# A change to a kernel

A Trainium2 kernel in Tile. Each change is traced through the code before it is run; then its result is given, and at the end why.

## The inputs

From the reference program:

~~~python
D_MODEL = 2048
BATCH = 1
SEQ = 256
DEPTH = 1
CHUNK = 64
Q_BLOCK = 128
D_PLE = 256
EPS = 1e-6
POOL_WIDTH = D_MODEL // 2
POOL_WINDOWS = (2, 4, 8, 16)
POOL_GROUPS = len(POOL_WINDOWS)
POOL_GROUP_WIDTH = POOL_WIDTH // POOL_GROUPS
V_HEAD = 128
MLA_HEADS = (D_MODEL // 2) // V_HEAD
MLA_WIDTH = MLA_HEADS * V_HEAD
QK_NOPE = 128
QK_ROPE = 64
QK_HEAD = QK_NOPE + QK_ROPE
Q_LORA = 512
KV_LORA = 512
ROPE_THETA = 10000.0
MIX_WIDTH = POOL_WIDTH + MLA_WIDTH
IN_COLS = POOL_WIDTH + Q_LORA + KV_LORA + QK_ROPE
PEER_HEADS = 8
PEER_NKEYS = 128
PEER_EXPERTS = PEER_NKEYS * PEER_NKEYS
PEER_DKEY = 256
PEER_HALF = PEER_DKEY // 2
PEER_TOPK = 16
PEER_TOK_BLOCK = 128
N_ATT_HEADS = 8
HEAD_DIM = 128
ATT_WIDTH = N_ATT_HEADS * HEAD_DIM
MOBA_BLOCK = 256
MOBA_TOPK = 3
Q_CHUNK = 128
N_SGU_GROUPS = 8
SGU_GROUP_DIM = 128
SGU_WIDTH = N_SGU_GROUPS * SGU_GROUP_DIM
SGU_CHUNK = 128
IN_WIDTH = 4 * ATT_WIDTH + 3 * SGU_WIDTH + 2 * D_MODEL
NEG_INF = -1e30
def setup_inputs(seed=0):
    out = dict(first_inputs(seed))
    for name, value in second_inputs(seed + 1).items():
        if name != "x":
            out[name + "_2"] = value
    return out
def setup_inputs(seed=0):
    import zlib
    import numpy as np
    out = dict(_drawn_inputs(seed))
    spreads = {}
    factors = {'mix_norm_gain': 3.028,
     'q_lat_gain': 8.0,
     'kv_lat_gain': 6.671,
     'q_norm_gain': 8.0,
     'k_norm_gain': 7.377,
     'ple_norm_gain': 193.078,
     'norm_g_2': 8.0,
     'q_norm_g_2': 34.932,
     'k_norm_g_2': 90.876,
     'sgu_norm_g_2': 24.292,
     'b_spatial_2': 9.861,
     'ffn_norm_gain': 4.114}
    for name, (base, spread) in spreads.items():
        noise = np.random.default_rng([zlib.crc32(name.encode()), seed]).standard_normal(out[name].shape)
        drawn = base * np.exp(spread * noise) if base else spread * noise
        out[name] = __import__('jax').numpy.asarray(drawn.astype(out[name].dtype))
    for name, factor in factors.items():
        out[name] = (out[name] * factor).astype(out[name].dtype)
    return out
~~~

## The kernel

This version passes the check below. Parts that the changes do not touch are left out, as marked.

~~~python
import math
from contextlib import ExitStack
import numpy as np
import concourse.bass as bass
import concourse.tile as tile
from concourse import mybir
from concourse._compat import with_exitstack
from concourse.masks import make_identity
F32 = mybir.dt.float32
F32R = mybir.dt.float32r
BF16 = mybir.dt.bfloat16
I32 = mybir.dt.int32
U32 = mybir.dt.uint32
AF = mybir.ActivationFunctionType
OP = mybir.AluOpType
AX = mybir.AxisListType.X
EPS = 1e-6
GC1 = math.sqrt(2.0 / math.pi)
GC3 = GC1 * 0.044715
NEG = -3.0e38
FH = 64
class Background:
    def __init__(self):
        self.gens, self.credit = [], 0.0
    def add(self, g):
        self.gens.append(g)
    def one(self):
        if not self.gens:
            return 0.0
        try:
            c = next(self.gens[0])
            return 1.0 if c is None else c
        except StopIteration:
            self.gens.pop(0)
            return 0.0
    def run(self, budget):
        self.credit = min(self.credit, 0.0) + budget
        while self.credit > 0 and self.gens:
            self.credit -= self.one()
    def drain(self):
        while self.gens:
            self.one()
        self.credit = 0.0
class Stream:
    def __init__(self):
        self.steps, self.ip, self.im = [], 0, 0
    def prep(self):
        while self.ip < len(self.steps) and self.ip <= self.im + self.steps[self.ip].la:
            if sum(s.nw for s in self.steps[self.im:self.ip + 1]) > 8:
                break
            self.steps[self.ip].prep()
            self.ip += 1
    def adv(self, n, bg=None, budget=1.0):
        for _ in range(n):
            self.prep()
            self.steps[self.im].mm()
            self.im += 1
            if bg is not None:
                bg.run(budget)
def pipelined(stages, n, cost):
    for i in range(n + len(stages) - 1):
        for s in reversed(range(len(stages))):
            if 0 <= i - s < n:
                stages[s](i - s)
        yield cost
@with_exitstack
def tile_kernel(ctx: ExitStack, tc: tile.TileContext, A, out, dbg=None):
    nc = tc.nc
    V, S, T, G, SP = nc.vector, nc.scalar, nc.tensor, nc.gpsimd, nc.sync
    PS = bass.MemoryType.PSUM
    dbg = dbg or {}
    const = ctx.enter_context(tc.tile_pool(name="const", bufs=1))
    wp = ctx.enter_context(tc.tile_pool(name="wp", bufs=1))
    xp = ctx.enter_context(tc.tile_pool(name="xp", bufs=1))
    psp = ctx.enter_context(tc.tile_pool(name="psp", bufs=4, space=PS))
    ctx.enter_context(tc.manual_schedule())
    def raw_tile():
        return wp.tile([128, 2048], F32, tag="raw", name="raw", bufs=3)
    def wh_tile():
        return wp.tile([128, 512], F32R, tag="wh", name="wh", bufs=8)
    def wl_tile():
        return wp.tile([128, 512], F32R, tag="wl", name="wl", bufs=8)
    def bank(tag):
        return psp.tile([128, 512], F32, tag=tag, name=tag)
    def dump(name, ap):
        if name in dbg:
            SP.dma_start(dbg[name], ap)
    def split(hi, lo, src):
        S.activation(hi, src, AF.Copy)
        V.tensor_tensor(lo, src, hi.bitcast(F32), op=OP.subtract)
    def split_scaled(hi, lo, src, col):
        S.activation(hi, src, AF.Copy, scale=col)
        V.scalar_tensor_tensor(lo, src, col, hi.bitcast(F32), op0=OP.mult, op1=OP.subtract)
    def rsqrt(y, m, n):
        ti = const.tile([128, 16], I32, tag="rs_i", name="rs_i", bufs=2)
        b = const.tile([128, 16], F32, tag="rs_b", name="rs_b", bufs=2)
        ti, b = ti[:, :n], b[:, :n]
        V.tensor_scalar(ti, m.bitcast(I32), 1, None, op0=OP.logical_shift_right)
        V.tensor_scalar(y.bitcast(I32), ti, -1.0, 1597463007.0, op0=OP.mult, op1=OP.add)
        for _ in range(3):
            V.scalar_tensor_tensor(b, y, -0.5, m, op0=OP.mult, op1=OP.mult)
            V.tensor_tensor(b, b, y, op=OP.mult)
            V.scalar_tensor_tensor(y, b, 1.5, y, op0=OP.add, op1=OP.mult)
    def rms_r(y, ssq, n, inv):
        m = const.tile([128, 16], F32, tag="rs_m", name="rs_m", bufs=2)[:, :n]
        V.tensor_scalar(m, ssq, inv, EPS, op0=OP.mult, op1=OP.add)
        rsqrt(y, m, n)
    h = const.tile([128, 2, 2048], F32, name="h")
    ident = const.tile([128, 128], F32, name="ident")
    make_identity(nc, ident)
    gc = const.tile([128, 92], F32, name="gc")
    gst = const.tile([16, 128], F32, name="gst")
    S.dma_start(gst, A["mix_norm_gain"][0].rearrange("(k p) -> k p", p=128))
    for c in range(4):
        S.dma_start(h[:, :, c * 512:(c + 1) * 512],
                    A["x"][0, :, c * 512:(c + 1) * 512].rearrange("(b p) c -> p b c", p=128))
    pt = bank("ms")
    T.transpose(pt[:, :16], gst, ident[:16, :16])
    S.activation(gc[:, :16], pt[:, :16], AF.Copy)
    cols = {"mix": 0}
    def gains_gen():
        g2t = const.tile([76, 128], F32, name="gst2")
        r0 = 0
        for name, ap, n in (
            ("ffn", A["ffn_norm_gain"][0].rearrange("(k p) -> k p", p=128), 16),
            ("ple", A["ple_norm_gain"][0].rearrange("(k p) -> k p", p=128), 16),
            ("n2", A["norm_g_2"][0].rearrange("(k p) -> k p", p=128), 16),
            ("pool", A["pool_scale"][0].rearrange("(k p) -> k p", p=128), 8),
            ("qlat", A["q_lat_gain"][0].rearrange("(k p) -> k p", p=128), 4),
            ("kvlat", A["kv_lat_gain"][0].rearrange("(k p) -> k p", p=128), 4),
            ("gq", A["q_norm_gain"][0:1, 0:128], 1),
            ("gk", A["k_norm_gain"][0:1, 0:128], 1),
            ("gq2", A["q_norm_g_2"][0:1], 1),
            ("gk2", A["k_norm_g_2"][0:1], 1),
            ("bs", A["b_spatial_2"][0], 8),
        ):
            G.dma_start(g2t[r0:r0 + n, :], ap)
            cols[name] = 16 + r0
            r0 += n
        for _ in range(6):
            yield 1.5
        pt = bank("ms")
        T.transpose(pt[:, :76], g2t, ident[:76, :76])
        S.activation(gc[:, 16:92], pt[:, :76], AF.Copy)
        yield 0.3
    def gcol(name, k=0):
        return gc[:, cols[name] + k:cols[name] + k + 1]
    def bcast(ap, n):
        return bass.AP(tensor=ap.tensor, offset=ap.offset, ap=[[0, 128], [1, n]])
    junk = const.tile([128, 512], BF16, name="junk")
    strm = Stream()
    bg = Background()
    class GStep:
        def __init__(self, g, k):
            self.g, self.k = g, k
            self.la = 3
            self.nw = len(g.chunks)
        def prep(self):
            g, k = self.g, self.k
            if k % g.kper == 0:
                n = min(g.kper, g.nk - k)
                raw = raw_tile()[:, :n * g.ncols].rearrange("p (k c) -> p k c", k=n)
                src = g.W[(g.k0 + k) * 128:(g.k0 + k + n) * 128, g.col0:g.col0 + g.ncols]
                SP.dma_start(raw, src.rearrange("(k p) c -> p k c", p=128))
                g.raw = raw
            raw = g.raw[:, k % g.kper, :]
            self.w = []
            for c0, sz in g.chunks:
                hi, lo = wh_tile()[:, :sz], wl_tile()[:, :sz]
                split(hi, lo, raw[:, c0:c0 + sz])
                self.w.append((hi, lo))
        def mm(self):
            g, k = self.g, self.k
            if k == 0:
                g.acc = [[bank(g.tags[c]) for c in range(len(g.chunks))] for tb in range(2)]
            first, last = k == 0, k == g.nk - 1
            for tb in range(2):
                xh, xl = g.lhs(k, tb)
                for c, (c0, sz) in enumerate(g.chunks):
                    hi, lo = self.w[c]
                    o = g.acc[tb][c][:, :sz]
                    T.matmul(o, xh, hi, start=first, stop=False)
# ... lines 183 to 193 left out
    def gemm(W, nk, col0, chunks, lhs, evac, k0=0, kper=2, tags=("acc", "acc", "ms"), after=None):
        g = Group()
        g.W, g.nk, g.col0, g.chunks, g.lhs, g.evac, g.k0, g.kper, g.tags, g.after = (
            W, nk, col0, chunks, lhs, evac, k0, kper, tags, after)
        g.ncols = sum(s for _, s in chunks)
        for k in range(nk):
            strm.steps.append(GStep(g, k))
    xt = {}
    def new_xt():
        xt["h"] = xp.tile([128, 16, 256], F32R, tag="xh", name="xh")
        xt["l"] = xp.tile([128, 16, 256], F32R, tag="xl", name="xl")
    def lhs_pair(hi, lo):
        return lambda k, tb: (hi()[:, k, tb * 128:(tb + 1) * 128], lo()[:, k, tb * 128:(tb + 1) * 128])
    lhs_x = lhs_pair(lambda: xt["h"], lambda: xt["l"])
    def transposed(src, col, hi, lo, j, n=2):
        pt = bank("ms")
        for kk in range(n):
            for tb in range(2):
                k = n * j + kk
                T.transpose(pt[:, kk * 256 + tb * 128:kk * 256 + (tb + 1) * 128],
                            src[:, tb, k * 128:(k + 1) * 128], ident)
        for kk in range(n):
            k = n * j + kk
            split_scaled(hi[:, k, :], lo[:, k, :], pt[:, kk * 256:(kk + 1) * 256], col(k))
    def xt_gen(gname, j0, j1):
        for j in range(j0, j1):
            transposed(h, lambda k: gcol(gname, k), xt["h"], xt["l"], j)
            yield
    def flat(t):
        return t.rearrange("p a b -> p (a b)")
    def small(name, n):
        return const.tile([128, n], F32, name=name)
    ssp = {n: const.tile([128, 2, 4], F32, name=f"ss_{n}") for n in ("mix", "ffn", "ple", "n2")}
    rr = {n: small(f"r_{n}", 2) for n in ("mix", "ffn", "ple", "n2")}
    def square_part(name, tb, c0):
        S.activation(junk, h[:, tb, c0:c0 + 512], AF.Square, accum_out=ssp[name][:, tb, c0 // 512:c0 // 512 + 1])
    def finish_r(name):
        ss = const.tile([128, 2], F32, tag="ss2", name="ss2", bufs=2)
        V.tensor_reduce(ss, ssp[name], AX, OP.add)
        rms_r(rr[name], ss, 2, 1.0 / 2048)
    pending = {n: [] for n in ssp}
    def squares_gen(name, after=None):
        while pending[name]:
            square_part(name, *pending[name].pop(0))
            yield 0.6
        if after:
            finish_r(name)
            after()
            yield 1.5
    def nothing():
        pass
    p1 = ExitStack()
    mx = p1.enter_context(tc.tile_pool(name="mx", bufs=1))
    def m8(shape, dt=F32, name="m8"):
        return mx.tile(shape, dt, tag="m8", name=name, bufs=7)
    lat = m8([128, 2, 1024], name="lat")
    krope = mx.tile([128, 2, 64], F32, name="krope")
    xpool = m8([128, 2, 1024], name="xpool")
    band = m8([128, 4, 384], name="band")
    r_lat = mx.tile([128, 4], F32, name="r_lat")
    L = {}
    tabs = {n: mx.tile([128, 2, 64], F32, name=n) for n in ("qc", "qs", "kc", "ks")}
    def ev_lat(tb, c0, sz, ps):
        r = rr["mix"][:, tb:tb + 1]
        n = min(sz, 1024 - c0)
        S.activation(lat[:, tb, c0:c0 + n], ps[:, :n], AF.Copy, scale=r)
        if n < sz:
            S.activation(krope[:, tb], ps[:, n:sz], AF.Copy, scale=r)
    def ev_pool(tb, c0, sz, ps):
        S.activation(xpool[:, tb, c0:c0 + sz], ps, AF.Copy, scale=rr["mix"][:, tb:tb + 1])
    def ev_q(i):
        def f(tb, c0, sz, ps):
            S.activation(L["q"][tb].rearrange("p h d -> p (h d)")[:, 768 * i + c0:768 * i + c0 + sz], ps, AF.Copy,
                         scale=r_lat[:, tb:tb + 1])
        return f
    def ev_kv(base):
        def f(tb, c0, sz, ps):
            S.activation(L["kv"][:, tb].rearrange("p h d -> p (h d)")[:, base + c0:base + c0 + sz], ps, AF.Copy,
                         scale=r_lat[:, 2 + tb:3 + tb])
        return f
    def ev_h(base, ss=None):
        def f(tb, c0, sz, ps):
            d = h[:, tb, base + c0:base + c0 + sz]
            V.tensor_tensor(d, ps, d, op=OP.add)
            if ss:
                pending[ss].append((tb, base + c0))
        return f
    gemm(A["w_in"][0], 16, 1024, [(0, 384), (384, 352), (736, 352)], lhs_x, ev_lat, kper=1)
    C512 = [(0, 512)]
    def ev_pool_at(base):
        return lambda tb, c0, sz, ps: ev_pool(tb, base + c0, sz, ps)
    gemm(A["w_in"][0], 16, 0, C512, lhs_x, ev_pool_at(0), kper=4)
    lhs_cq = lhs_pair(lambda: L["cq"][:, 0], lambda: L["cq"][:, 1])
    lhs_ck = lhs_pair(lambda: L["ck"][:, 0], lambda: L["ck"][:, 1])
    for i in range(2):
        gemm(A["w_uq"][0], 4, 768 * i, [(0, 384), (384, 384)], lhs_cq, ev_q(i))
    for i in range(2):
        gemm(A["w_ukv"][0], 4, 1024 * i, C1024, lhs_ck, ev_kv(1024 * i))
    gemm(A["w_in"][0], 16, 512, C512, lhs_x, ev_pool_at(512), kper=4)
    for i in range(2):
        gemm(A["w_out"][0], 8, 1024 * i, C1024, lhs_pair(lambda: L["yph"], lambda: L["ypl"]), ev_h(1024 * i))
    ot = {}
    for i in range(2):
        gemm(A["w_out"][0], 8, 1024 * i, C1024, lhs_pair(lambda: ot["h"], lambda: ot["l"]),
             ev_h(1024 * i, "ffn"), k0=8)
    def ev_pq(i):
        def f(tb, c0, sz, ps):
            if i:
                S.activation(pq2[i][:, tb, c0:c0 + sz], ps, AF.Copy)
            else:
                S.activation(pq2[i][:, tb, c0:c0 + sz], ps, AF.Copy, scale=rr["ffn"][:, tb:tb + 1])
        return f
    for i in range(2):
        gemm(A["w_pq"][0], 16, 1024 * i, C1024, lhs_x, ev_pq(i))
    new_xt()
    strm.prep()
    bg.add(xt_gen("mix", 0, 8))
    bg.one()
    bg.one()
    def setup_gen():
        rg = mx.tile([128, 2, 64], F32, name="rg")
        G.dma_start(rg[:, 0], bcast(A["q_norm_gain"][0, 128:192], 64))
        G.dma_start(rg[:, 1], bcast(A["k_norm_gain"][0, 128:192], 64))
        posi = mx.tile([128, 2], I32, name="posi")
        G.dma_start(posi, A["positions"][0].rearrange("(b p) -> p b", p=128))
        inv = mx.tile([128, 32], F32, name="inv")
        for i in range(32):
            G.memset(inv[:, i:i + 1], float(np.float32(10000.0 ** (-(2 * i) / 64.0))))
        scr = m8([128, 4, 384], name="scr")
        dlt, rec, ge, eq = scr[:, 0], scr[:, 1], scr[:, 2], scr[:, 3]
        G.iota(dlt[:, 0:256], pattern=[[1, 256]], base=0, channel_multiplier=-1,
               allow_small_or_imprecise_dtypes=True)
        G.iota(dlt[:, 256:384], pattern=[[1, 128]], base=0, channel_multiplier=-1,
               allow_small_or_imprecise_dtypes=True)
        G.memset(rec[:, 16:384], 1.0 / 16)
        G.iota(rec[:, 0:16], pattern=[[1, 16]], base=1, channel_multiplier=0,
               allow_small_or_imprecise_dtypes=True)
        yield 1.0
        posf = mx.tile([128, 2], F32, name="posf")
        V.tensor_copy(posf, posi)
        ang = mx.tile([128, 2, 32], F32, name="ang")
        for tb in range(2):
            V.tensor_scalar(ang[:, tb], inv, posf[:, tb:tb + 1], None, op0=OP.mult)
        yield 0.5
        MAGIC = 12582912.0
        C1 = 6.28125
        C2 = float(np.float32(np.round((2 * math.pi - C1) * 2.0 ** 21) / 2.0 ** 21))
        C3 = float(np.float32(2 * math.pi - C1 - C2))
        trig = mx.tile([128, 2, 2, 32], F32, name="trig")
        kk = mx.tile([128, 2, 32], F32, name="kk")
        for j, sh in ((0, 0.25), (1, 0.0)):
            V.tensor_scalar(kk, ang, 1.0 / (2 * math.pi), sh, op0=OP.mult, op1=OP.add)
            V.tensor_scalar(kk, kk, MAGIC, None, op0=OP.add)
            V.tensor_scalar(kk, kk, MAGIC, None, op0=OP.subtract)
            yield 0.5
            r = trig[:, j]
            V.scalar_tensor_tensor(r, kk, -C1, ang, op0=OP.mult, op1=OP.add)
            V.scalar_tensor_tensor(r, kk, -C2, r, op0=OP.mult, op1=OP.add)
            V.scalar_tensor_tensor(r, kk, -C3, r, op0=OP.mult, op1=OP.add)
            if j == 0:
                V.tensor_scalar(r, r, math.pi / 2, None, op0=OP.add)
            V.tensor_scalar(r, r, 3.1415925, -3.1415925, op0=OP.min, op1=OP.max)
            yield 0.8
        yield 3.0
        S.activation(trig, trig, AF.Sin)
        yield 3.0
        for gi, (cn, sn) in enumerate((("qc", "qs"), ("kc", "ks"))):
            for j, n in ((0, cn), (1, sn)):
                V.tensor_tensor(tabs[n].rearrange("p b (u i) -> p b u i", u=2),
                                trig[:, j][:, :, None, :].to_broadcast([128, 2, 2, 32]),
                                rg[:, gi].rearrange("p (u i) -> p u i", u=2)[:, None].to_broadcast([128, 2, 2, 32]),
                                op=OP.mult)
            yield 0.5
        V.reciprocal(rec[:, 0:16], rec[:, 0:16])
        yield 0.3
        V.tensor_scalar(ge, dlt, 0.0, None, op0=OP.is_ge)
        V.tensor_scalar(eq, dlt, 0.0, None, op0=OP.is_equal)
        yield 0.8
        for g, w in enumerate((2, 4, 8, 16)):
            b = band[:, g]
            V.scalar_tensor_tensor(b, dlt, float(w), ge, op0=OP.is_lt, op1=OP.mult)
            V.scalar_tensor_tensor(b, rec, 1.0 / w, b, op0=OP.max, op1=OP.mult)
            V.tensor_tensor(b, b, eq, op=OP.subtract)
            yield 1.5
    def mixstat_gen():
        for c in range(4):
            for tb in range(2):
                square_part("mix", tb, c * 512)
                yield 0.5
        finish_r("mix")
        yield 1.5
    setup = Background()
    setup.add(gains_gen())
    setup.add(mixstat_gen())
    setup.add(setup_gen())
    for j in range(8):
        strm.adv(1)
        bg.one()
        setup.run(1.0)
        strm.adv(1, setup, 1.0)
    bg.drain()
    ssl = mx.tile([128, 6], F32, name="ssl")
    def lat_gen():
        L["cq"] = m8([128, 2, 4, 256], F32R, "cq")
        L["ck"] = m8([128, 2, 4, 256], F32R, "ck")
        lk = lat[:, :, 512:1024]
        for j in range(2):
            transposed(lat, lambda k: gcol("qlat", k), L["cq"][:, 0], L["cq"][:, 1], j)
            yield
        for j in range(2):
            transposed(lk, lambda k: gcol("kvlat", k), L["ck"][:, 0], L["ck"][:, 1], j)
            yield
        for tb in range(2):
            for i, src in enumerate((lat[:, tb, 0:512], lat[:, tb, 512:1024], krope[:, tb])):
                S.activation(junk[:, :src.shape[-1]], src, AF.Square, accum_out=ssl[:, 2 * i + tb:2 * i + tb + 1])
        yield
        rms_r(r_lat, ssl[:, 0:4], 4, 1.0 / 512)
        yield
    bg.add(lat_gen())
    for _ in range(16):
        strm.adv(1, bg, 0.6)
        if not bg.gens:
            setup.run(0.6)
    bg.drain()
    L["q"] = [m8([128, 8, 192], name=f"q{tb}") for tb in range(2)]
    L["kv"] = mx.tile([128, 2, 8, 256], F32, name="kv")
    def pool_gen():
        dT = xp.tile([128, 8, 256], F32, tag="xh", name="dT")
        wpool = L["wpool"]
        yp = xp.tile([128, 2, 8, 256], F32R, tag="xl", name="yp")
        yph, ypl = L["yph"], L["ypl"] = yp[:, 0], yp[:, 1]
        for c2 in range(4):
            pt = bank("ms")
            for i in range(2):
                c = 2 * c2 + i
                T.matmul(pt[:, i * 256:(i + 1) * 256], xpool[:, 0, c * 128:(c + 1) * 128], band[:, c2, 0:256],
                         start=True, stop=False)
                T.matmul(pt[:, i * 256 + 128:(i + 1) * 256], xpool[:, 1, c * 128:(c + 1) * 128],
                         band[:, c2, 256:384], start=False, stop=True)
            S.activation(dT[:, 2 * c2:2 * c2 + 2, :].rearrange("p a b -> p (a b)"), pt, AF.Copy)
            yield
        for g in range(4):
            pt = bank("ms")
            for i in range(2):
                for k in range(2):
                    T.matmul(pt[:, i * 256:(i + 1) * 256], wpool[:, g, k, i * 128:(i + 1) * 128],
                             dT[:, 2 * g + k, :], start=(k == 0), stop=(k == 1))
            for i in range(2):
                split_scaled(yph[:, 2 * g + i, :], ypl[:, 2 * g + i, :], pt[:, i * 256:(i + 1) * 256],
                             gcol("pool", 2 * g + i))
            yield
    qkn = {}
    qkr = {n: mx.tile([128, 4, 256], F32, name=n) for n in ("qTr", "kTr")}
    rqk = {n: mx.tile([128, 2, 8], F32, name=n) for n in ("rq", "rk")}
    ssh = mx.tile([128, 2, 8], F32, name="ssh")
    sqp = mx.tile([128, 8, 64], F32, name="sqp")
    def sumsq(src, n):
        for tb in range(2):
            for hd in range(8):
                S.activation(junk[:, :n], src[tb][:, hd, 0:n], AF.Square, accum_out=ssh[:, tb, hd:hd + 1])
            yield 0.5
    def rotate(dst, x, ct, st, tmp):
        n = x.shape[1]
        cb = ct[:, None, :].to_broadcast([128, n, 64])
        sb = st[:, None, :].to_broadcast([128, n, 64])
        V.tensor_tensor(dst, x, cb, op=OP.mult)
        V.tensor_tensor(tmp, x, sb, op=OP.mult)
        V.tensor_tensor(dst[:, :, 0:32], dst[:, :, 0:32], tmp[:, :, 32:64], op=OP.subtract)
        V.tensor_tensor(dst[:, :, 32:64], dst[:, :, 32:64], tmp[:, :, 0:32], op=OP.add)
    def nope_T(dst, src, colname, hd):
        pt = bank("ms")
        for i in range(2):
            for tb in range(2):
                T.transpose(pt[:, i * 256 + tb * 128:i * 256 + (tb + 1) * 128], src[tb][:, hd + i, 0:128], ident)
        S.activation(dst[:, hd:hd + 2, :].rearrange("p a b -> p (a b)"), pt, AF.Copy, scale=gcol(colname))
    def rope_T(dst, rot, j):
        pt = bank("ms")
        for i in range(2):
            for tb in range(2):
                T.transpose(pt[:, i * 256 + tb * 128:i * 256 + (tb + 1) * 128],
                            rot[:, tb, 4 * j + 2 * i:4 * j + 2 * i + 2, :].rearrange("p a b -> p (a b)"), ident)
        V.tensor_copy(dst[:, 2 * j:2 * j + 2, :].rearrange("p a b -> p (a b)"), pt)
    def q_gen():
        q_sb = L["q"]
        yield from sumsq(q_sb, 192)
        rq = flat(rqk["rq"])
        rms_r(rq, flat(ssh), 16, 1.0 / 192)
        V.tensor_scalar(rq, rq, 192 ** -0.5, None, op0=OP.mult)
        yield 1.5
        rot = m8([128, 2, 8, 64], name="rot")
        qkn["qTn"] = m8([128, 8, 256], name="qTn")
        for tb in range(2):
            rotate(rot[:, tb], q_sb[tb][:, :, 128:192], tabs["qc"][:, tb], tabs["qs"][:, tb], sqp)
            yield 1.0
            nope_T(qkn["qTn"], q_sb, "gq", 4 * tb)
            yield 1.0
            nope_T(qkn["qTn"], q_sb, "gq", 4 * tb + 2)
            yield 1.0
        for j in range(2):
            rope_T(qkr["qTr"], rot, j)
            yield 0.7
    krot = mx.tile([128, 2, 64], F32, name="krot")
    def k_gen():
        rk = rqk["rk"]
        kvt = [L["kv"][:, 0], L["kv"][:, 1]]
        yield from sumsq(kvt, 128)
        V.tensor_tensor(ssh, ssh, ssl[:, 4:6][:, :, None].to_broadcast([128, 2, 8]), op=OP.add)
        rms_r(flat(rk), flat(ssh), 16, 1.0 / 192)
        yield 1.5
        rot = m8([128, 2, 8, 64], name="rot")
        qkn["kTn"] = m8([128, 8, 256], name="kTn")
        for tb in range(2):
            rotate(krot[:, tb:tb + 1], krope[:, tb:tb + 1], tabs["kc"][:, tb], tabs["ks"][:, tb],
                   sqp[:, 0:1])
        yield 1.0
        for tb in range(2):
            V.tensor_tensor(kvt[tb][:, :, 0:128], kvt[tb][:, :, 0:128],
                            rk[:, tb][:, :, None].to_broadcast([128, 8, 128]), op=OP.mult)
            yield 1.2
        for tb in range(2):
            V.tensor_tensor(rot[:, tb], krot[:, tb:tb + 1].to_broadcast([128, 8, 64]),
                            rk[:, tb][:, :, None].to_broadcast([128, 8, 64]), op=OP.mult)
        yield 1.2
        for hd in range(0, 8, 2):
            nope_T(qkn["kTn"], kvt, "gk", hd)
            yield 0.6
        for j in range(2):
            rope_T(qkr["kTr"], rot, j)
            yield 0.7
    mask1 = mx.tile([128, 256], F32, name="mask1")
    G.memset(mask1, 0.0)
    G.memset(mask1[0:64, 192:256], -1e30)
    def softmax(pool, s, ps, rcol, mask, n):
        V.scalar_tensor_tensor(s[:, :n], ps, rcol, mask[:, 256 - n:256], op0=OP.mult, op1=OP.add)
        nm = pool.tile([128, 2], F32, tag="nm", name="nm", bufs=6)
        V.tensor_reduce(nm[:, 0:1], s[:, :n], AX, OP.max, negate=True)
        return nm
    def softmax2(s, nm, n):
        S.activation(s[:, :n], s[:, :n], AF.Exp, bias=nm[:, 0:1], accum_out=nm[:, 1:2])
        V.reciprocal(nm[:, 1:2], nm[:, 1:2])
        S.activation(s[:, :n], s[:, :n], AF.Copy, scale=nm[:, 1:2])
    def probs_T(pool, s0, s1):
        pt = bank("ms")
        T.transpose(pt[:, 0:128], s0[:, 0:128], ident)
        T.transpose(pt[:, 128:256], s1[:, 0:128], ident)
        T.transpose(pt[:, 256:384], s1[:, 128:256], ident)
        pT = pool.tile([128, 384], F32, tag="pT", name="pT", bufs=2)
        S.activation(pT, pt[:, 0:384], AF.Copy)
        return pT
    odone = [0]
    def att_gen():
        rq, kv = rqk["rq"], L["kv"]
        sv, nv, pv = {}, {}, {}
        def scores(hd):
            r, i = 64 * (hd % 2), hd // 2
            ps = bank("ms")
            for tb in range(2):
                n = 128 * (tb + 1)
                o = ps[:, tb * 256:tb * 256 + n]
                T.matmul(o, qkn["qTn"][:, hd, tb * 128:(tb + 1) * 128], qkn["kTn"][:, hd, 0:n], start=True, stop=False)
                T.matmul(o, qkr["qTr"][r:r + 64, i, tb * 128:(tb + 1) * 128], qkr["kTr"][r:r + 64, i, 0:n],
                         start=False, stop=True)
            sv[hd] = [mx.tile([128, 256], F32, tag=f"s{tb}", name=f"s{tb}", bufs=3) for tb in range(2)]
            nv[hd] = [softmax(mx, sv[hd][tb], ps[:, tb * 256:tb * 256 + 128 * (tb + 1)], rq[:, tb, hd:hd + 1], mask1,
                              128 * (tb + 1)) for tb in range(2)]
        def exps(hd):
            for tb in range(2):
                softmax2(sv[hd][tb], nv[hd][tb], 128 * (tb + 1))
        def probs(hd):
            pv[hd] = probs_T(mx, *sv[hd])
        def outs(hd):
            po = bank("ms")
            T.matmul(po[:, 0:256], kv[:, 0, hd, 128:256], pv[hd][:, 0:256], start=True, stop=False)
            T.matmul(po[:, 128:256], kv[:, 1, hd, 128:256], pv[hd][:, 256:384], start=False, stop=True)
            split(ot["h"][:, hd, :], ot["l"][:, hd, :], po[:, 0:256])
            odone[0] = hd + 1
        yield from pipelined((scores, exps, probs, outs), 8, 1.9)
    strm.adv(8, setup, 0.8)
    bg.add(q_gen())
    strm.adv(8, bg, 1.3)
    bg.add(k_gen())
    for _ in range(12):
        strm.adv(1, bg, 0.8)
        setup.run(0.5)
    setup.drain()
    L["wpool"] = raw_tile().rearrange("p (g k c) -> p g k c", g=4, k=2)
    SP.dma_start(L["wpool"], A["w_pool"][0].rearrange("g (k p) c -> p g k c", p=128))
    strm.adv(4, bg, 0.8)
    strm.prep()
    bg.drain()
    bg.add(pool_gen())
    ot["h"] = m8([128, 8, 256], F32R, "oth")
    ot["l"] = m8([128, 8, 256], F32R, "otl")
    bg.drain()
    bg.add(att_gen())
    strm.adv(16, bg, 1.5)
    for k in range(8):
        while odone[0] <= k:
            bg.one()
        strm.adv(1, bg, 1.5)
    bg.drain()
    dump("oth", ot["h"].bitcast(F32))
    strm.adv(2)
    new_xt()
    bg.add(xt_gen("ffn", 0, 4))
    bg.add(squares_gen("ffn"))
    strm.adv(6, bg, 1.1)
    bg.drain()
    bg.add(xt_gen("ffn", 4, 8))
    bg.add(squares_gen("ffn", nothing))
    p1.close()
    dump("h1", h)
    if "stop1" in dbg:
        bg.drain()
        return
    p2 = ExitStack()
    tk = p2.enter_context(tc.tile_pool(name="tk", bufs=1))
    big = p2.enter_context(tc.tile_pool(name="big", bufs=1))
    PT = big.tile([128, FH, 256], F32, name="PT")
    pq2 = [PT[:, FH - 24 + 8 * i:FH - 16 + 8 * i, :].rearrange("p a b -> p (a b)").rearrange("p (b c) -> p b c", b=2)
           for i in range(2)]
    skT = PT[:, FH - 8:FH, :].rearrange("p a b -> p (a b)").rearrange("p (s n) -> p s n", s=16)
    def t1(dt, name):
        return tk.tile([128, 256], dt, tag="t1", name=name, bufs=5)
    def g2(shape, dt=F32, name="g2"):
        return tk.tile(shape, dt, tag="g2", name=name, bufs=5)
    iota = tk.tile([128, 16], F32, name="iota")
    G.iota(iota, pattern=[[1, 16]], base=0, channel_multiplier=0, allow_small_or_imprecise_dtypes=True)
    r_bc = tk.tile([128, 256], F32, name="r_bc")
    iota8 = tk.tile([128, 128, 8], BF16, name="iota8")
    G.iota(iota8, pattern=[[1, 128], [0, 8]], base=0, channel_multiplier=0, allow_small_or_imprecise_dtypes=True)
    eT = tk.tile([128, 2, 256], BF16, name="eT")
    gT = tk.tile([128, 3, 256], BF16, name="gT")
    vsel2 = [tk.tile([128, 8, 16], F32, name=f"vsel{s}") for s in range(2)]
    i122 = [[tk.tile([128, 8, 16], F32, name=f"i{s}{b}") for s in range(2)] for b in range(2)]
    csel2 = [tk.tile([128, 8, 16], U32, name=f"csel{s}") for s in range(2)]
    esel = [tk.tile([128, 128], F32, name=f"e{s}") for s in range(2)]
    gsel = tk.tile([128, 128], F32, name="gsel")
    PP = {}
    state = {"fdone": 0, "tdone": 0, "bank": "ms"}
    class UStep:
        nw = 4
        def __init__(self, half, f):
            self.half, self.f = half, f
            self.la = 0 if half and not f else 1
        def prep(self):
            e = (self.half * FH + self.f) * 128
            raw = raw_tile()[:, 0:2048]
            SP.dma_start(raw, A["expert_u"][0, e:e + 128, :])
            self.u = []
            for q in range(4):
                pt = bank("ms")
                for i in range(4):
                    k = 4 * q + i
                    T.transpose(pt[:, i * 128:(i + 1) * 128], raw[:, k * 128:(k + 1) * 128], ident)
                hi, lo = wh_tile(), wl_tile()
                split(hi, lo, pt)
                self.u.append((hi, lo))
# ... lines 652 to 659 left out
            u_finish()
            a = t1(F32, "ga")
            S.activation(a, acc, AF.Square)
            S.activation(a, a, AF.Copy, scale=GC3, bias=GC1)
            V.tensor_tensor(a, a, acc, op=OP.mult)
            pend.append((self.f, acc, a))
    pend = []
    def u_finish():
        if not pend:
            return
        f, x, a = pend.pop()
        S.activation(a, a, AF.Tanh)
        td = state["tdone"]
        if td:
            V.scalar_tensor_tensor(a[:, :td], a[:, :td], 1.0, x[:, :td], op0=OP.add, op1=OP.mult)
            V.tensor_tensor(PT[:, f, :td], a[:, :td], PT[:, f, :td], op=OP.mult)
        if td < 256:
            V.scalar_tensor_tensor(PT[:, f, td:], a[:, td:], 1.0, x[:, td:], op0=OP.add, op1=OP.mult)
        state["fdone"] = f + 1
    class VStep:
        la = 1
        nw = 4
        acc = None
        def __init__(self, half, f):
            self.half, self.f = half, f
        def prep(self):
            e = (self.half * FH + self.f) * 128
            raw = raw_tile()[:, 0:2048]
            SP.dma_start(raw, A["expert_v"][0, e:e + 128, :])
            ph = t1(F32R, "ph")
            pl = t1(F32R, "pl")
            split(ph, pl, PT[:, self.f, :])
            self.p = (ph, pl)
            self.w = []
            for c in range(4):
                hi, lo = wh_tile(), wl_tile()
                split(hi, lo, raw[:, c * 512:(c + 1) * 512])
                self.w.append((hi, lo))
        def mm(self):
            first, last = self.f == 0, self.f == FH - 1
            if first:
                VStep.acc = [[bank("acc" if tb == 0 else "ms") for c in range(4)] for tb in range(2)]
            ph, pl = self.p
            for tb in range(2):
                t = slice(tb * 128, (tb + 1) * 128)
                for c in range(4):
                    o = VStep.acc[tb][c]
                    T.matmul(o, ph[:, t], self.w[c][0], start=first, stop=False)
                    T.matmul(o, ph[:, t], self.w[c][1], start=False, stop=False)
                    T.matmul(o, pl[:, t], self.w[c][0], start=False, stop=last)
            if last:
                for tb in range(2):
                    for c in range(4):
                        d = h[:, tb, c * 512:(c + 1) * 512]
                        V.tensor_tensor(d, VStep.acc[tb][c], d, op=OP.add)
                        if self.half == 1:
                            pending["ple"].append((tb, c * 512))
    for half in range(2):
        for f in range(FH):
            strm.steps.append(UStep(half, f))
        for f in range(FH):
            strm.steps.append(VStep(half, f))
    def sk_gen():
        sk = raw_tile().rearrange("p (a b) -> p a b", a=16)
        S.dma_start(sk[:, 0:8], A["sub_k1"][0].rearrange("h n d -> n h d"))
        S.dma_start(sk[:, 8:16], A["sub_k2"][0].rearrange("h n d -> n h d"))
        pt = bank("ms")
        for tb in range(2):
            T.transpose(pt[:, tb * 128:(tb + 1) * 128], rr["ffn"][:, tb:tb + 1].to_broadcast([128, 128]), ident)
        V.tensor_copy(r_bc, pt[:, 0:256])
        yield
        yield
        yield
        yield
        for j in range(4):
            pt = bank("ms")
            for i in range(4):
                T.transpose(pt[:, i * 128:(i + 1) * 128], sk[:, 4 * j + i, :], ident)
            S.activation(skT[:, 4 * j:4 * j + 4, :].rearrange("p a b -> p (a b)"), pt, AF.Copy)
            yield
    def p_gen():
        pin = g2([128, 2, 256], name="pin")
        S.dma_start(pin, A["p"][0, 0].rearrange("(b p) c -> p b c", p=128))
        PP["h"] = g2([128, 2, 256], F32R, "pph")
        PP["l"] = g2([128, 2, 256], F32R, "ppl")
        yield 3.0
        pt = bank("ms")
        for kk in range(2):
            for tb in range(2):
                T.transpose(pt[:, kk * 256 + tb * 128:kk * 256 + (tb + 1) * 128],
                            pin[:, tb, kk * 128:(kk + 1) * 128], ident)
        split(flat(PP["h"]), flat(PP["l"]), pt)
        yield
    def scores_gen(grp):
        for h2 in range(2):
            qT = []
            for i in range(2):
                hd = 2 * h2 + i
                pt = bank(state["bank"])
                for side in range(2):
                    for tb in range(2):
                        c0 = hd * 256 + side * 128
                        T.transpose(pt[:, side * 256 + tb * 128:side * 256 + (tb + 1) * 128],
                                    pq2[grp][:, tb, c0:c0 + 128], ident)
                t = g2([128, 2, 256], name="qT")
                S.activation(t.rearrange("p a b -> p (a b)"), pt, AF.Copy)
                qT.append(t)
                yield 0.5
            for tb in range(2):
                ps = bank(state["bank"])
                for i in range(2):
                    for side in range(2):
                        T.matmul(ps[:, (2 * i + side) * 128:(2 * i + side + 1) * 128],
                                 qT[i][:, side, tb * 128:(tb + 1) * 128],
                                 skT[:, side * 8 + 4 * grp + 2 * h2 + i, :], start=True, stop=True)
                s = g2([128, 4, 128], name="sc")
                S.activation(s.rearrange("p a b -> p (a b)"), ps, AF.Copy)
                yield 0.5
                yield from topk_pair(tb, 4 * grp + 2 * h2, s)
    def top16(vals, idx, src, n):
        tmp = g2([128, 256], name="mr")[:, :n]
        V.max(vals[:, 0:8], src)
        V.max_index(idx[:, 0:8], vals[:, 0:8], src)
        V.match_replace(tmp, vals[:, 0:8], src, NEG)
        V.max(vals[:, 8:16], tmp)
        V.max_index(idx[:, 8:16], vals[:, 8:16], tmp)
    def topk_pair(tb, h0, s):
        vsel, i12, csel = vsel2[tb], i122[tb], csel2[tb]
        for i in range(2):
            hd = h0 + i
            v12 = tk.tile([128, 2, 16], F32, tag="v12", name="v12", bufs=2)
            ix = tk.tile([128, 2, 16], U32, tag="ix", name="ix", bufs=2)
            for side in range(2):
                top16(v12[:, side], ix[:, side], s[:, 2 * i + side, :], 128)
                S.activation(i12[side][:, hd, :], ix[:, side], AF.Copy)
            yield 2.1
            cand = g2([128, 16, 16], name="cand")
# ... lines 797 to 800 left out
    def topk_gen(tb):
        vsel, i12, csel = vsel2[tb], i122[tb], csel2[tb]
        ci = csel.rearrange("p a b -> p (a b)")
        rc = tk.tile([128, 128], U32, tag="rc", name="rc", bufs=2)
        rf = tk.tile([128, 8, 16], F32, tag="rf", name="rf", bufs=2)
# ... lines 806 to 822 left out
        sm = tk.tile([128, 8], F32, tag="sm", name="sm", bufs=2)
# ... lines 824 to 841 left out
    def gate_gen(half, cost):
        if half:
            V.tensor_scalar(eT[:, 0, :], eT[:, 0, :], -float(FH), None, op0=OP.add)
        def one_hots(b):
            t = slice(8 * b, 8 * b + 8)
            o2 = g2([128, 128, 8], BF16, "o2")
            o1 = tk.tile([128, FH, 8], BF16, tag="o1", name="o1", bufs=1)
            o3 = tk.tile([128, 3, FH, 8], BF16, tag="o3", name="o3", bufs=2)
            V.tensor_tensor(o2, iota8, eT[:, 1:2, t].to_broadcast([128, 128, 8]), op=OP.is_equal)
            V.tensor_tensor(o1, iota8[:, 0:FH], eT[:, 0:1, t].to_broadcast([128, FH, 8]), op=OP.is_equal)
            V.tensor_tensor(o3, o1[:, None].to_broadcast([128, 3, FH, 8]),
                            gT[:, :, None, t].to_broadcast([128, 3, FH, 8]), op=OP.mult)
            return o2, o3
        def products(oh):
            acc = bank("acc")
            o2, o3 = oh
            for j in range(8):
                for i in range(3):
                    T.matmul(acc[:, j * FH:(j + 1) * FH], o2[:, :, j], o3[:, i, :, j], start=(i == 0), stop=(i == 2))
            return acc
        def place(b, acc):
            fd = state["fdone"]
            av = acc.rearrange("p (t f) -> p f t", f=FH)
            tt = slice(8 * b, 8 * b + 8)
            if fd:
                V.tensor_tensor(PT[:, 0:fd, tt], av[:, 0:fd], PT[:, 0:fd, tt], op=OP.mult)
            if fd < FH:
                S.activation(PT[:, fd:FH, tt], av[:, fd:FH], AF.Copy)
            state["tdone"] = 8 * b + 8
# ... lines 871 to 882 left out
    def xs_gen():
        def scaled(k):
            x[k] = t1(F32, "xs")
            V.tensor_tensor(x[k], xt["h"][:, k, :].bitcast(F32), xt["l"][:, k, :].bitcast(F32), op=OP.add)
            V.tensor_tensor(x[k], x[k], r_bc, op=OP.mult)
        def parts(k):
            split(xt["h"][:, k, :], xt["l"][:, k, :], x.pop(k))
        x = {}
        yield from pipelined((scaled, parts), 16, 1.0)
# ... lines 892 to 930 left out
    def ev_pp(base):
        def f(tb, c0, sz, ps):
            S.activation(pp[:, tb, base + c0:base + c0 + sz], ps, AF.Copy, scale=0.5)
        return f
    def ev_gate(base):
        def f(tb, c0, sz, ps):
            t = g2([128, 512], name="gt")
            S.activation(t, ps, AF.Tanh, scale=rhalf[:, tb:tb + 1])
            c = base + c0
            gated.append((t, pp[:, tb, c:c + sz], h[:, tb, c:c + sz]))
            pending["n2"].append((tb, c))
        return f
    gated = []
    def add_gated():
        for t, proj, d in gated:
            V.scalar_tensor_tensor(t, t, 1.0, proj, op0=OP.add, op1=OP.mult)
            V.tensor_tensor(d, d, t, op=OP.add)
        gated.clear()
# ... lines 949 to 955 left out
    def t8(dt=F32):
        return b8.tile([128, 2048], dt, tag="b8", name="b8", bufs=9)
    B = {}
    def nat(n):
        return B[n].rearrange("p (b c) -> p b c", b=2)
    def get(n, tb):
        return B[n].rearrange("p (b h d) -> p b h d", b=2, d=128)[:, tb]
    def ev_plain(n):
        def f(tb, c0, sz, ps):
            if n not in B:
                B[n] = t8()
            S.activation(nat(n)[:, tb, c0:c0 + sz], ps, AF.Copy, scale=r2[:, tb:tb + 1])
        return f
    def ev_tanh(n):
        def f(tb, c0, sz, ps):
            if n not in B:
                B[n] = t8()
            S.activation(nat(n)[:, tb, c0:c0 + sz], ps, AF.Tanh, scale=r2h[:, tb:tb + 1])
        return f
    def gelu_gen(n):
        for tb in range(2):
            for c in range(2):
                x = nat(n)[:, tb, c * 512:(c + 1) * 512]
                a = b8.tile([128, 512], F32, tag="ga2", name="ga2", bufs=3)
                S.activation(a, x, AF.Square)
                V.tensor_scalar(a, a, GC3, GC1, op0=OP.mult, op1=OP.add)
                V.tensor_tensor(a, a, x, op=OP.mult)
                yield
                S.activation(a, a, AF.Tanh)
                V.scalar_tensor_tensor(x, a, 1.0, x, op0=OP.add, op1=OP.mult)
                yield
    def silu_gen(n):
        for tb in range(2):
            for c in range(2):
                x = nat(n)[:, tb, c * 512:(c + 1) * 512]
                a = b8.tile([128, 512], F32, tag="ga2", name="ga2", bufs=3)
                S.activation(a, x, AF.Tanh, scale=0.5)
                V.scalar_tensor_tensor(x, a, 1.0, x, op0=OP.add, op1=OP.mult)
                yield
    def head_ss(n):
        for tb in range(2):
            for c in range(2):
                a = b8.tile([128, 512], F32, tag="ga2", name="ga2", bufs=3)
                S.activation(a, nat(n)[:, tb, c * 512:(c + 1) * 512], AF.Square)
                V.tensor_reduce(ss8[:, tb, 4 * c:4 * c + 4], a.rearrange("p (h d) -> p h d", d=128), AX, OP.add)
    def qstat_gen():
        head_ss("q")
        yield
        rms_r(flat(rq2), flat(ss8), 16, 1.0 / 128)
        V.tensor_scalar(flat(rq2), flat(rq2), 128 ** -0.5, None, op0=OP.mult)
        yield
    def kstat_gen():
        head_ss("k")
        yield
        rms_r(flat(rk2), flat(ss8), 16, 1.0 / 128)
        yield
        for tb in range(2):
            V.tensor_tensor(get("k", tb), get("k", tb), rk2[:, tb][:, :, None].to_broadcast([128, 8, 128]), op=OP.mult)
            yield
    def ws_gen():
        S.dma_start(sgain, bcast(A["sgu_norm_g_2"][0], 128))
        w = b8.tile([128, 8, 128], F32, name="wsn")
# ... lines 1018 to 1030 left out
    def att2_gen():
        B["att"] = t8()
        for hd in range(8):
# ... lines 1034 to 1037 left out
            qk = b8.tile([128, 2, 256], F32, tag="qk", name="qk", bufs=2)
# ... lines 1039 to 1046 left out
            s = [b8.tile([128, 256], F32, tag=f"s{tb}", name=f"s{tb}", bufs=2) for tb in range(2)]
# ... lines 1048 to 1062 left out
    TT = {}
# ... lines 1064 to 1078 left out
    def ya_gen():
        for tb in range(2):
            V.tensor_tensor(nat("att")[:, tb], nat("att")[:, tb], nat("za")[:, tb], op=OP.mult)
            yield
        dump("att", nat("att"))
        yield
        yield from to_T("a", "att", 0.5)
    def vnorm_gen():
        head_ss("vb")
        yield
        rms_r(flat(rv2), flat(ss8), 16, 0.25 / 128)
        V.tensor_scalar(flat(rv2), flat(rv2), 0.5, None, op0=OP.mult)
        yield
        for tb in range(2):
            for g in range(8):
                x = get("vb", tb)[:, g, :]
                V.scalar_tensor_tensor(x, x, rv2[:, tb, g:g + 1], sgain, op0=OP.mult, op1=OP.mult)
            yield
# ... lines 1097 to 1113 left out
    def on(*gens):
        def f():
            for g in gens:
                bg.add(g())
        return f
    W2 = A["w_in_2"][0]
    for n, i, ev, after in (
        ("q", 0, ev_plain, on(qstat_gen)),
        ("k", 1, ev_plain, on(kstat_gen)),
        ("v", 2, ev_plain, on(att2_gen)),
        ("za", 3, ev_plain, on(lambda: silu_gen("za"))),
        ("vb", 5, ev_plain, on(lambda: gelu_gen("vb"), vnorm_gen, ya_gen)),
# ... lines 1126 to 1133 left out
    def ev_ya(i):
        def f(tb, c0, sz, ps):
            d = nat(f"ga{i}")[:, tb, c0:c0 + sz]
            V.scalar_tensor_tensor(d, d, 1.0, ps, op0=OP.add, op1=OP.mult)
        return f
    def ev_yb(i):
        def f(tb, c0, sz, ps):
            d = nat(f"gb{i}")[:, tb, c0:c0 + sz]
            a = nat(f"ga{i}")[:, tb, c0:c0 + sz]
            V.scalar_tensor_tensor(d, d, 1.0, ps, op0=OP.add, op1=OP.mult)
            V.tensor_tensor(a, a, d, op=OP.add)
        return f
    def pair_T(n):
        return lhs_pair(lambda: TT[n + "h"].rearrange("p (k t) -> p k t", k=8),
                        lambda: TT[n + "l"].rearrange("p (k t) -> p k t", k=8))
# ... lines 1149 to 1151 left out
    def ev_out(base):
        def f(tb, c0, sz, ps):
            d = h[:, tb, base + c0:base + c0 + sz]
            V.scalar_tensor_tensor(d, ps, 0.5, d, op0=OP.mult, op1=OP.add)
            SP.dma_start(out[0, tb * 128:(tb + 1) * 128, base + c0:base + c0 + sz], d)
        return f
    for i in range(2):
# ... lines 1159 to 1190 left out
    b8 = p3.enter_context(tc.tile_pool(name="b8", bufs=1))
    ss8 = b8.tile([128, 2, 8], F32, name="ss8")
    rq2 = b8.tile([128, 2, 8], F32, name="rq2")
    rk2 = b8.tile([128, 2, 8], F32, name="rk2")
    rv2 = b8.tile([128, 2, 8], F32, name="rv2")
    mask2 = b8.tile([128, 256], F32, name="mask2")
# ... lines 1197 to 1199 left out
    sgain = b8.tile([128, 128], F32, name="sgain")
    wsT = b8.tile([128, 8, 128], F32, name="wsT")
# ... lines 1202 to 1213 left out
    def merged_gen(i, j0, j1):
        for j in range(j0, j1):
            pt = bank("ms")
            for kk in range(2):
                for tb in range(2):
                    k = 2 * j + kk
                    T.transpose(pt[:, kk * 256 + tb * 128:kk * 256 + (tb + 1) * 128],
                                nat(f"ga{i}")[:, tb, k * 128:(k + 1) * 128], ident)
            k0 = 8 * i + 2 * j
            split(flat(xt["h"][:, k0:k0 + 2, :]), flat(xt["l"][:, k0:k0 + 2, :]), pt)
            yield
# ... lines 1225 to 1237 left out
_INS = ['x', 'p', 'positions', 'mix_norm_gain', 'w_in', 'w_pool', 'pool_scale', 'q_lat_gain', 'kv_lat_gain', 'w_uq',
# ... lines 1239 to 1241 left out
_OUT = (1, 256, 2048)
def kernel(**inputs):
# ... lines 1244 to 1247 left out
    for name in _INS:
        a = np.ascontiguousarray(inputs[name])
        arrays[f"in_{name}_dram"] = a
        aps[name] = nc.dram_tensor(f"in_{name}_dram", a.shape, mybir.dt.from_np(a.dtype), kind="ExternalInput").ap()
    out = nc.dram_tensor("out_0_dram", _OUT, F32, kind="ExternalOutput").ap()
# ... lines 1253 to 1257 left out
~~~

## The check

Each version is built for the chip and then run in the instruction-level simulator with its race detector on. The run must end, and the outputs must be finite and agree with the reference within bounds. A version can fail by a data race, a semaphore race, a deadlock, NaN or inf, wrong values, a read of memory that it has not written, or a refusal by the build. The simulator fills memory that was never written with NaN and refuses most reads of bytes that still belong to an earlier tile. Tile gives a tile its slot at its first write; tiles of one tag take their slots in the order in which the code first writes them, while other ready work may be reordered; a deadlock over slots is found when the kernel is built.

## Change 1, to the kernel above

~~~diff
--- before.py
+++ after.py
@@ -110,10 +110,10 @@
     make_identity(nc, ident)
     gc = const.tile([128, 92], F32, name="gc")
     gst = const.tile([16, 128], F32, name="gst")
+    def load_x(c0, c1):
+        SP.dma_start(h[:, :, c0:c1], A["x"][0, :, c0:c1].rearrange("(b p) c -> p b c", p=128))
+    load_x(0, 256)
     S.dma_start(gst, A["mix_norm_gain"][0].rearrange("(k p) -> k p", p=128))
-    for c in range(4):
-        S.dma_start(h[:, :, c * 512:(c + 1) * 512],
-                    A["x"][0, :, c * 512:(c + 1) * 512].rearrange("(b p) c -> p b c", p=128))
     pt = bank("ms")
     T.transpose(pt[:, :16], gst, ident[:16, :16])
     S.activation(gc[:, :16], pt[:, :16], AF.Copy)
@@ -306,9 +306,14 @@
     for i in range(2):
         gemm(A["w_pq"][0], 16, 1024 * i, C1024, lhs_x, ev_pq(i))
     new_xt()
-    strm.prep()
+    strm.steps[0].prep()
+    load_x(256, 512)
+    strm.ip = 1
     bg.add(xt_gen("mix", 0, 8))
     bg.one()
+    strm.prep()
+    for c in range(1, 4):
+        load_x(c * 512, (c + 1) * 512)
     bg.one()
     def setup_gen():
         rg = mx.tile([128, 2, 64], F32, name="rg")
@@ -406,7 +411,7 @@
         for tb in range(2):
             for i, src in enumerate((lat[:, tb, 0:512], lat[:, tb, 512:1024], krope[:, tb])):
                 S.activation(junk[:, :src.shape[-1]], src, AF.Square, accum_out=ssl[:, 2 * i + tb:2 * i + tb + 1])
-        yield
+                yield 0.6
         rms_r(r_lat, ssl[:, 0:4], 4, 1.0 / 512)
         yield
     bg.add(lat_gen())
@@ -451,7 +456,8 @@
         for tb in range(2):
             for hd in range(8):
                 S.activation(junk[:, :n], src[tb][:, hd, 0:n], AF.Square, accum_out=ssh[:, tb, hd:hd + 1])
-            yield 0.5
+                if hd % 2:
+                    yield 0.7
     def rotate(dst, x, ct, st, tmp):
         n = x.shape[1]
         cb = ct[:, None, :].to_broadcast([128, n, 64])
@@ -723,11 +729,11 @@
         sk = raw_tile().rearrange("p (a b) -> p a b", a=16)
         S.dma_start(sk[:, 0:8], A["sub_k1"][0].rearrange("h n d -> n h d"))
         S.dma_start(sk[:, 8:16], A["sub_k2"][0].rearrange("h n d -> n h d"))
+        yield
         pt = bank("ms")
         for tb in range(2):
             T.transpose(pt[:, tb * 128:(tb + 1) * 128], rr["ffn"][:, tb:tb + 1].to_broadcast([128, 128]), ident)
         V.tensor_copy(r_bc, pt[:, 0:256])
-        yield
         yield
         yield
         yield
~~~

### Trace

1. Hunks, in order.
   - Input load: four ACT-queue loads of `h` become SP-queue `load_x` calls; only columns 0:256 come first.
   - Start-up: `strm.steps[0].prep()`, `load_x(256, 512)`, `strm.ip = 1`, one background step, `strm.prep()`, then three 512-column loads. Touches tags `raw`, `wh`, `wl` and buffer `h`.
   - `lat_gen`: one `yield` (cost 1.0) becomes a `yield 0.6` after each of six squares. Touches the budget only, through `bg` and the `setup` queue behind it.
   - `sumsq`: `yield 0.5` per `tb` becomes `yield 0.7` after every second head.
   - `sk_gen`: one of its yields moves ahead of the `r_bc` transposes; touches `rr["ffn"]`, `r_bc` and an `ms` bank.

2. Input load. Does any transpose read columns of `h` before their load is issued?
   - `xt_gen("mix", 0, 8)` at j=0 reads k=0,1, columns 0:256, written by `load_x(0, 256)`.
   - The second `bg.one()` is j=1, columns 256:512, written by `load_x(256, 512)`.
   - j=2 to 7 read columns 512:2048; the loop `for c in range(1, 4)` writes 512:1024, 1024:1536 and 1536:2048 before it.
   - `mixstat_gen` runs later still. Tile supplies the waits on the DMA semaphores.
   
   All 2048 columns are covered once, and each load precedes its reader in the code.

3. Start-up preparation. Does setting `strm.ip = 1` by hand skip or repeat a step?
   - Step 0 has been prepared once. `strm.prep()` starts at ip=1 with im=0: `nw` is 3 per step, so the sum is 6 for ip=1 (prepared) and 9 for ip=2, which exceeds 8 and breaks.
   - Steps 0 and 1 use two of three `raw` slots and six of eight `wh` and `wl` slots.
   
   The state equals that of the old single `prep()`.

4. `setup` in the first 16 stream steps. `Background.run` adds the budget and works while the credit is above 0, so an item starts when the cost charged before it is below the total budget so far.
   - The eight trips give `setup.run(1.0)` and `strm.adv(1, setup, 1.0)`, 16.0 in all.
   - `gains_gen` costs 6·1.5 + 0.3 = 9.3; `mixstat_gen` costs 8·0.5 + 1.5 = 5.5; together 14.8.
   - `setup_gen`'s items then start at these cumulative costs: iotas 14.8; `ang` 15.8; first `kk` 16.3; first `r` 16.8; second `kk` 17.6; second `r` 18.1; the empty `yield 3.0` 18.9; `Sin` 21.9; `tabs` q 24.9; `tabs` k 25.4; reciprocal 25.9.
   - With budget 16.0 the iotas and `ang` are issued and 16.3 is charged. `finish_r("mix")` starts at 13.3, before the sixteenth `mm` (budget 15 by then).
   
   This phase has the old budgets, so `ev_lat` still has its `rr["mix"]`.

5. The next 16 steps: `strm.adv(1, bg, 0.6)`, and `if not bg.gens: setup.run(0.6)`. How many turns are left for `setup` now?
   - Before the change `lat_gen` cost 4 + 1 + 1 = 6.0, used up about trip 11 (6.6), which left six setup runs, 3.6.
   - Now there are four 1.0 yields, six 0.6 yields and a last 1.0: 8.6. At trip 14 the budget is 8.4, still short. At trip 15 it is 9.0, the generator ends and is popped.
   - Setup therefore runs only on trips 15 and 16: 1.2 instead of 3.6. Its total is 17.2, and the items starting at 16.3 and 16.8 run, charging to 17.6.

   `lat_gen` itself finishes inside the phase, so `L["cq"]`, `L["ck"]` and `r_lat` exist for the later steps. The setup queue is what falls behind.

6. `strm.adv(8, setup, 0.8)` adds 6.4.
   - Before: 16.0 + 3.6 + 6.4 = 26.0, and the item writing `qc` and `qs` starts at 24.9, so it was issued, as were the `tabs` k item at 25.4 and the reciprocal at 25.9.
   - Now: 17.2 + 6.4 = 23.6. The items starting at 17.6, 18.1, 18.9 and 21.9 run; the last is `S.activation(trig, trig, AF.Sin)`, which charges to 24.9.
   - 24.9 is above 23.6, so `V.tensor_tensor(tabs[n]...)` has not been issued for any of the four tables.

   The margin is 1.3, far beyond rounding of the sums.

7. Does `q_gen` reach its read of `tabs` before `setup` is served again? `bg.add(q_gen()); strm.adv(8, bg, 1.3)` gives 10.4 and runs `bg` only.
   - New `sumsq` has hd=1,3,5,7 for each of two `tb`: eight yields of 0.7, 5.6.
   - `rms_r` charges 1.5, to 7.1.
   - The next item starts at 7.1, below 10.4: `rotate(rot[:, tb], ..., tabs["qc"][:, tb], tabs["qs"][:, tb], sqp)` for tb=0.
   - Two `nope_T` items bring it to 10.1, still below 10.4, so the tb=1 rotate is issued too.

   The dearer `sumsq` delays the read but not past this phase.

8. When are the tables written? In `for _ in range(12)` each trip runs `strm.adv(1, bg, 0.8)` and then `setup.run(0.5)`: totals 24.1, 24.6, 25.1. The q tables are first written on the third trip, after both rotates in the code. Tile's dependencies follow the order in which code issues accesses, so no wait can place a later write before an earlier read. `cb = ct[:, None, :]` is a view of `tabs["qc"]`, and no other printed line writes that tile. `V.tensor_tensor(dst, x, cb, op=OP.mult)` reads bytes that nobody has written.

9. Remaining places.
   - `k_gen` follows `q_gen` in `bg`; `setup.drain()` comes before `pool_gen`, so `band` is complete there.
   - `sk_gen`'s moved yield issues the `rr["ffn"]` read later and keeps four plain yields before the `skT` loop. Where it is queued is left out.
   - The DMA loads moved to SP are plain copies, which either HWDGE queue may issue.

10. Weighing. The load order and the early preparation close. The deciding fault is fixed by the budgets, independent of run-time schedule: the `lat_gen` yields take 2.4 of setup's budget, leaving 23.6 where 24.9 must be exceeded, and `rotate` in `q_gen` reads `tabs["qc"]` and `tabs["qs"]` before their first write. Its first appearance should be a read of never-written memory; NaN further on would only be its consequence.

Verdict before the run: it reads memory that it has not written, or goes out of bounds (chance of passing: 4 in 100).

### Result

The version read memory that it had not written, or went out of bounds.

~~~text
RuntimeError: Attempt to read data for sbuf tensor qc_99 (id: 24) accessed memory that's uninitialized
~~~

## Trying a fix

Steps 5 to 7 of the trace found this fault: `qc_99` is the tile `tabs["qc"]`, read by `rotate` in `q_gen`. Setup must pass 25.4 by then for all four tables; raising the last setup phase restores 26.0 and keeps the finer yields in `lat_gen`.

~~~diff
--- before.py
+++ after.py
@@ -575,5 +575,5 @@
             odone[0] = hd + 1
         yield from pipelined((scores, exps, probs, outs), 8, 1.9)
-    strm.adv(8, setup, 0.8)
+    strm.adv(8, setup, 1.1)
     bg.add(q_gen())
     strm.adv(8, bg, 1.3)
~~~

Setup now reaches 17.2 + 8.8 = 26.0, so the q tables (24.9), the k tables (25.4) and the reciprocal (25.9) are issued before `q_gen` is added. `band` keeps its place in the next loop, after the last `ck` matmul frees an `m8` slot. The remaining risk is the longer `q_gen` and `k_gen`, which run on into later phases; `bg.drain()` finishes both before `pool_gen`, so a hidden second fault looks unlikely. Chance of passing: 90 in 100.

The patched version passed the check.

The pass confirms that raising setup's budget cures the fault; the build and the simulator accepted the patched version, which was not run on a chip. The patch adds no wait. It issues the k tables and the reciprocal before `q_gen` too, as before the change, though only the q tables are read in that phase. The patch packs 2.4 more of setup's budget into those eight steps and keeps all hunks, none of which was tested alone. Another place is `setup.run(0.6)`: 1.8 on both remaining trips also gives 26.0.

## Why change 1 failed

A read issued before a tile's first write has no writer to wait for. The rule comes from code order, and the message bears it out. Before the change, the cheaper `lat_gen` left setup six runs in the 16-trip loop, so both tables were written before `q_gen` was added. On a chip (not run) the rotation would multiply whatever bytes SBUF held there, with nothing to guarantee right values.

The trace in hindsight. The forecast was right, and by the true cause. Steps 4 to 8 decided it, and their sums hold on a recount: 14.8 before `setup_gen`, 8.6 for `lat_gen`, setup served on trips 15 and 16 only. The result confirms the unwritten read. Step 9 left open where `sk_gen` is queued, as those lines are left out; the patched version changes nothing there, so its pass accepts that move and the moved loads as parts of the whole, in the simulator only.

To carry over. Where cost budgets decide when generators are served, recount them after any change to a yield or its cost, including in a queue that is served only after another empties, and check that the first write of each tile is still issued before its first read.
